# A change to a kernel

A Trainium2 kernel in Tile. Each change is traced through the code before it is run; then its result is given, and at the end why.

## The inputs

From the reference program:

~~~python
D_MODEL = 1024
BATCH = 1
SEQ = 1024
DEPTH = 1
DEC_BATCH = 8
DEC_SEQ = 1
PAST_LEN = 8192
PAGE_SIZE = 128
EXPAND = 2
D_INNER = EXPAND * D_MODEL
HEAD_DIM = 64
N_HEADS = D_INNER // HEAD_DIM
N_GROUPS = 8
HEADS_PER_GROUP = N_HEADS // N_GROUPS
D_STATE = 128
CONV_WIDTH = 4
CONV_DIM = D_INNER + 2 * N_GROUPS * D_STATE
CHUNK = 128
POOL_DIM = D_MODEL
POOL_WINDOWS = (2, 4, 8, 16)
N_POOL_GROUPS = len(POOL_WINDOWS)
POOL_GROUP_DIM = POOL_DIM // N_POOL_GROUPS
POOL_BUF = max(POOL_WINDOWS) - 1
D_FF = -(-8 * D_MODEL // (3 * 256)) * 256
IN_WIDTHS = (D_INNER, CONV_DIM, N_HEADS, POOL_DIM, D_MODEL, D_MODEL)
IN_DIM = sum(IN_WIDTHS)
EPS = 1e-6
kernel_name = 'hybrid_ssd_pool_gated_decoder_step'
_drawn_inputs = setup_inputs
def setup_inputs(seed: int = 0) -> dict:
    key = jax.random.key(seed)
    ks = jax.random.split(key, 24)
    f32 = jnp.float32
    nrm = lambda k, s, sc: jax.random.normal(k, s, f32) * sc
    gain = lambda k, n: 1.0 + nrm(k, (DEPTH, n), 0.05)
    dt0 = jnp.exp(jax.random.uniform(ks[10], (DEPTH, N_HEADS), f32, np.log(1e-3), np.log(1e-1)))
    return {
        'x_prompt': nrm(ks[0], (BATCH, SEQ, D_MODEL), 1.0),
        'x_sample': nrm(ks[1], (DEC_BATCH, DEC_SEQ, D_MODEL), 1.0),
        'state_conv': nrm(ks[2], (DEPTH, DEC_BATCH, CONV_WIDTH - 1, CONV_DIM), 1.0),
        'state_ssm': nrm(ks[3], (DEPTH, DEC_BATCH, N_HEADS, HEAD_DIM, D_STATE), 0.1),
        'state_pool': nrm(ks[4], (DEPTH, DEC_BATCH, POOL_BUF, POOL_DIM), 1.0),
        'norm_mix_pre': gain(ks[5], D_MODEL),
        'norm_mix_post': gain(ks[6], D_MODEL),
        'norm_ffn_pre': gain(ks[7], D_MODEL),
        'norm_ffn_post': gain(ks[8], D_MODEL),
        'w_in': nrm(ks[9], (DEPTH, D_MODEL, IN_DIM), D_MODEL ** -0.5),
        'conv_w': nrm(ks[11], (DEPTH, CONV_WIDTH, CONV_DIM), CONV_WIDTH ** -0.5),
        'conv_b': nrm(ks[12], (DEPTH, CONV_DIM), 0.01),
        'dt_bias': dt0 + jnp.log(-jnp.expm1(-dt0)),
        'a_log': jnp.log(jax.random.uniform(ks[13], (DEPTH, N_HEADS), f32, 1.0, 16.0)),
        'd_skip': 1.0 + nrm(ks[14], (DEPTH, N_HEADS), 0.1),
        'ssm_norm': gain(ks[15], D_INNER),
        'w_pool_group': nrm(ks[16], (DEPTH, N_POOL_GROUPS, POOL_GROUP_DIM, POOL_GROUP_DIM), POOL_GROUP_DIM ** -0.5),
        'pool_scale': 1.0 + nrm(ks[17], (DEPTH, POOL_DIM), 0.1),
        'w_branch_a': nrm(ks[18], (DEPTH, D_INNER, D_MODEL), D_INNER ** -0.5),
        'w_branch_b': nrm(ks[19], (DEPTH, POOL_DIM, D_MODEL), POOL_DIM ** -0.5),
        'w_out': nrm(ks[20], (DEPTH, D_MODEL, D_MODEL), D_MODEL ** -0.5),
        'w_ffn_in': nrm(ks[21], (DEPTH, D_MODEL, 2 * D_FF), D_MODEL ** -0.5),
        'w_ffn_out': nrm(ks[22], (DEPTH, D_FF, D_MODEL), D_FF ** -0.5),
    }
def setup_inputs(seed=0):
    import zlib
    import numpy as np
    out = dict(_drawn_inputs(seed))
    spreads = {}
    factors = {'conv_b': 3.791}
    for name, (base, spread) in spreads.items():
        noise = np.random.default_rng([zlib.crc32(name.encode()), seed]).standard_normal(out[name].shape)
        drawn = base * np.exp(spread * noise) if base else spread * noise
        out[name] = __import__('jax').numpy.asarray(drawn.astype(out[name].dtype))
    for name, factor in factors.items():
        out[name] = (out[name] * factor).astype(out[name].dtype)
    return out
~~~

## The kernel

This version passes the check below. Parts that the changes do not touch are left out, as marked.

~~~python
from contextlib import ExitStack
import concourse.bass as bass
import concourse.tile as tile
from concourse import mybir
from concourse.masks import make_identity
from concourse._compat import with_exitstack
F32 = mybir.dt.float32
F32R = mybir.dt.float32r
AF = mybir.ActivationFunctionType
ALU = mybir.AluOpType
AX = mybir.AxisListType
PSUM = bass.MemoryType.PSUM
DRAM = bass.MemoryType.DRAM
P = 128
SEQ = 1024
NS = 8
T = SEQ + NS
W = T // 3
KT = 8
TH = [slice(i * W, (i + 1) * W) for i in range(3)]
G = 8
R = 4
NCH = 8
EPS = 1e-6
UW = 1060
# ... lines 26 to 29 left out
TOK = (0, 128, 216)
LTH = (slice(0, 384), slice(384, 768), slice(768, T))
# ... lines 32 to 34 left out
Q = T // 4
QS = [slice(i * Q, (i + 1) * Q) for i in range(4)]
TOKQ = (0, 128, 130)
FILL = 4
UNITS = [u for i in range(FILL, NFF) for u in [(i, (0, 1))] + [(i - FILL, (1,))] * (i < 2 * FILL)]
PRODS = (("pj", "B11"), ("Sy", "B21"), ("pj", "T2"), ("T", "T1"), ("Sy", "B22"), ("pj", "T3"), ("pj", "T4"))
# ... lines 41 to 51 left out
PAIRS = ("ga0 u2 z0 u3 ga1 x0 z1 x1 b0 z2 c0 ga2 x2 z3 x3 z4 b1 c1 ga3 x4 z5 x5 gb0 b2 z6 c2 gb1 x6 x7 z7 b3 gb2 c3 gb3").split()
# ... lines 53 to 56 left out
PP_GSSM, PP_PSC, PP_CB, PP_CW, PP_D = 32, 48, 56, 88, 216
NPP = 232
WZ, WX, WB, WC, WU, WGA, WGB = 0, 16, 32, 40, 48, 56, 64
def schedule(main, side, at, extra=(), run=None):
    for n, _ in enumerate(main):
        for i, m in enumerate(extra):
            if m == n:
                run(i)
        for _ in range(at.count(n)):
            next(side, None)
    for _ in side:
        pass
def interleave(main, side, steps):
    for n, _ in enumerate(main):
        for _ in range(int((n + 1) * steps) - int(n * steps) if side is not None else 0):
            if next(side, StopIteration) is StopIteration:
                side = None
                break
    if side is not None:
        for _ in side:
            pass
@with_exitstack
def layer_kernel(ctx: ExitStack, tc: tile.TileContext, xT, wi, wdt, wpool, wbr, wo, wfi,
                 wff, wfo, pp, rows, prevc, prevp, sssm,
                 yT, o_conv, o_ssmp, o_ssms, o_poolp, o_pools):
    nc = tc.nc
    sync, act, dve, pool, pe = nc.sync, nc.scalar, nc.vector, nc.gpsimd, nc.tensor
    const = ctx.enter_context(tc.tile_pool(name="const", bufs=1))
    rp = ctx.enter_context(tc.tile_pool(name="rp", bufs=NR))
    wp = ctx.enter_context(tc.tile_pool(name="wp", bufs=2))
    dram = ctx.enter_context(tc.tile_pool(name="scr", bufs=1, space=DRAM))
    ps_ctx = ExitStack()
    ps = [ps_ctx.enter_context(tc.tile_pool(name="ps", bufs=2, space=PSUM))]
    xp_ctx = ExitStack()
# ... lines 91 to 98 stand in the diff
    def pair_base(name):
        kind = name.rstrip("0123456789")
        return {"ga": WGA, "gb": WGB, "u": WU, "x": WX, "z": WZ, "b": WB, "c": WC}[kind] + 2 * int(name[len(kind):])
    def want(key, src, n=1024, eng=dve, rows_=False, raw=None):
        plan.append((key, src if len(src.shape) == 2 else src.rearrange("p k c -> p (k c)"), n, eng, rows_, raw))
    def plan_weights():
        for blk in range(4):
            want(("in", WU + blk), wi[WU + blk], eng=pool if blk == 1 else dve)
        want(("pool", 0), wpool[0], 512)
        for n, name in enumerate(PAIRS):
            for i in range(2):
# ... lines 110 to 112 left out
        for s in range(3):
            for ob in range(KT):
                want(("br", s, ob), wbr[s, ob], eng=dve if s == 2 else pool)
        for i, (order, kept) in enumerate(WOUT):
# ... lines 117 to 122 left out
        for j, _ in UNITS:
# ... lines 124 to 129 left out
    def w_dma():
        i = stage["nd"]
        if i < len(plan):
            _, src, n, _, _, kind = plan[i]
            if kind == "big":
                raw = big(n, "wu")
            elif kind == "xp":
                raw = xp.tile([P, T], F32, name="wu", tag="x")[:, :n]
            else:
                raw = wp.tile([P, n], F32, name="wr", tag="wr", bufs=2)
            sync.dma_start(out=raw, in_=src)
            stage["raw"].append(raw)
            stage["nd"] += 1
    def w_split():
        i = stage["ns"]
        if i < len(plan) and plan[i][5] is None:
            _, _, n, eng, rows_, _ = plan[i]
            raw = stage["raw"].pop(0)
            if rows_:
                wh, wl = row(n, F32R, "wh"), row(n, F32R, "wl")
            else:
                wh = wp.tile([P, n], F32R, name="wh", tag="wh", bufs=2)
                wl = wp.tile([P, n], F32R, name="wl", tag="wl", bufs=2)
            act.copy(out=wh, in_=raw)
# ... lines 154 to 157 left out
    def load_w(*key):
# ... lines 159 to 164 left out
        return stage["split"].pop(i)
    def load_raw(*key):
# ... lines 167 to 170 left out
        raw = stage["raw"].pop(0)
        w_dma()
        return raw
    x_rows = [xp.tile([P, T], F32, name="xrow", tag="x") if k < 4 else row(name="xrow") for k in range(KT)]
    def load_x(th):
        for k in range(KT):
            sync.dma_start(out=x_rows[k][:, TH[th]], in_=xT[:, k, TH[th]])
# ... lines 178 to 186 left out
    act.dma_start(out=rbc, in_=rows.unsqueeze(0).broadcast_to([P, 64]))
# ... lines 188 to 191 left out
    eps4 = const.tile([P, 1], F32, name="eps4")
    dve.memset(eps4, 4 * EPS)
    ones = const.tile([P, P], F32, name="ones")
    dve.memset(ones, 1.0)
    ident = const.tile([P, P], F32, name="ident")
    make_identity(nc, ident)
    tri = const.tile([P, P], F32, name="tri")
    pool.affine_select(out=tri, in_=ones, pattern=[[1, P]], compare_op=ALU.is_ge, fill=0.0, base=0,
# ... lines 200 to 205 left out
    def pcol(base, i):
        return ppt[:, base + i:base + i + 1]
# ... lines 208 to 211 left out
    def sum_cols(bk, src, toks=TOK, c0=0):
        for i, off in enumerate(toks):
            pe.matmul(bk[:, c0 + i:c0 + i + 1], src[:, off:off + P], ones[:, 0:1], start=True, stop=True)
    def rstd_diag(bk, scale, epst, n=3):
        a = const.tile([P, 6], F32, name="na", tag="na", bufs=2)[:, :n]
        r = const.tile([P, 6], F32, name="nr", tag="nr", bufs=2)[:, :n]
        t = const.tile([P, 6], F32, name="nt", tag="nt", bufs=2)[:, :n]
        act.activation(out=r, in_=bk[:, 0:n], func=AF.Sqrt, scale=scale, bias=epst)
        dve.tensor_scalar(out=a, in0=bk[:, 0:n], scalar1=scale, scalar2=epst, op0=ALU.mult, op1=ALU.add)
        dve.reciprocal(out=r, in_=r)
        dve.tensor_tensor(out=t, in0=r, in1=r, op=ALU.mult)
        dve.scalar_tensor_tensor(out=t, in0=t, scalar=-0.5, in1=a, op0=ALU.mult, op1=ALU.mult)
        dve.scalar_tensor_tensor(out=r, in0=t, scalar=1.5, in1=r, op0=ALU.add, op1=ALU.mult)
        dgs = []
        dr = row(n * P, name="dg")
        for i in range(n):
            dg = dr[:, i * P:(i + 1) * P]
            dve.tensor_scalar(out=dg, in0=ident, scalar1=r[:, i:i + 1], scalar2=None, op0=ALU.mult)
            dgs.append(dg)
        return dgs
    def rstd_spread(dgs, toks=TOK, fence=None):
        ob = bank("T")
        for i, off in enumerate(toks):
            lo = toks[1] + P - off if i == 2 else 0
            mm = pe.matmul(ob[:, off + lo:off + P], ones, dgs[i][:, lo:P], start=True, stop=True)
        if fence is not None:
            fence.append(mm.ins)
        return ob[:, :toks[2] + P]
    def rstd_bank(bk, scale, eps):
        return rstd_spread(rstd_diag(bk, scale, eps))
    xh = [None] * KT
    xl = [None] * KT
    def in_squares(th):
        sacc = row(W, name="sacc0")
        for k in range(KT):
            if k == 0:
                act.activation(out=sacc, in_=x_rows[k][:, TH[th]], func=AF.Square)
            else:
                sq = row(W, name="sq")
                act.activation(out=sq, in_=x_rows[k][:, TH[th]], func=AF.Square)
                (pool if th else dve).tensor_tensor(out=sacc, in0=sacc, in1=sq, op=ALU.add)
        return sacc
    def in_rstd(sacc):
        bk = bank("T")
        sum_cols(bk, sacc)
        return rstd_diag(bk, 1.0 / 1024, eps1)
    def in_scale(th, rB):
        los = []
        sl = TH[th]
        for k in range(KT):
            if th == 0:
                xh[k] = row(dt=F32R, name="xh")
                xl[k] = row(dt=F32R, name="xl")
            with tc.issue_after(los[k - 2]) if k >= 2 else ExitStack():
                dve.scalar_tensor_tensor(out=x_rows[k][:, sl], in0=x_rows[k][:, sl], scalar=pcol(PP_G1, k),
                                         in1=rB, op0=ALU.mult, op1=ALU.mult)
            hi = act.copy(out=xh[k][:, sl], in_=x_rows[k][:, sl])
            lo = dve.tensor_tensor(out=xl[k][:, sl], in0=x_rows[k][:, sl], in1=xh[k][:, sl], op=ALU.subtract)
            los.append(lo.ins)
# ... lines 271 to 273 left out
    def in_units(wts, th, mids=()):
        pts = [bank("pj")[:, :W] for _ in wts]
        for k in range(KT):
            bs = slice(k * P, (k + 1) * P)
            for pt, (wh, wl) in zip(pts, wts):
                last = mm3(pt, wh[:, bs], wl[:, bs], xh[k][:, TH[th]], xl[k][:, TH[th]], k == 0, k == KT - 1)
# ... lines 280 to 283 left out
    def in_unit(wt, th):
        return in_units([wt], th)[0]
    def load_in(blk):
        return load_w("in", blk)
    s_yb = dram.tile([KT, P, T], F32, name="s_yb")
# ... lines 289 to 291 left out
    def pool_proj(gi, first=False):
# ... lines 293 to 299 left out
        def evac(kb, th, pt):
            act.copy(out=us[kb][:, 16 + th * W:16 + (th + 1) * W], in_=pt)
# ... lines 302 to 325 left out
    def pool_group(gi, us):
        w = 2 << gi
        ds = []
        for kb in range(2):
            blk = 2 * gi + kb
            U = us[kb]
# ... lines 332 to 340 left out
            a, st, i = U, 1, 0
# ... lines 342 to 369 left out
    def pool_mix(gi, dh, dl, wts=None):
        wh, wl = wts or load_w("pool", gi)
        for ob in range(2):
            blk = 2 * gi + ob
            yb = row(name="yb")
# ... lines 375 to 381 left out
    dtT = const.tile([P, 9, 32], F32, name="dtT")
    wend = const.tile([P, 8, 32], F32, name="wend")
    acT = const.tile([P, 8, 32], F32, name="acT")
    cd = const.tile([P, 8, 32], F32, name="cd")
    dts = const.tile([P, 2, P], F32, name="dts")
    s_ac = dram.tile([8, 32, P], F32, name="s_ac")
    s_ea = dram.tile([8, 32, P], F32, name="s_ea")
# ... lines 389 to 404 left out
        return act.copy(out=d4[:, TH[th]], in_=pt[:, :W]).ins
    def dt_phase(cp):
        pd = bank("T")
        for c in range(9):
            cs = slice(c * P, (c + 1) * P) if c < 8 else slice(T - P, T)
            pe.matmul(pd[:, c * 32:(c + 1) * 32], d4[:, cs], id4, start=True, stop=True)
        x3 = row(288, name="dx")
        xv = x3.rearrange("p (c h) -> p c h", h=32)
# ... lines 413 to 446 left out
        act.copy(out=acf, in_=b1[:, 0:256])
# ... lines 448 to 475 left out
        for r2 in range(2):
# ... lines 477 to 515 left out
    s_z = dram.tile([16, P, T], F32, name="s_z")
# ... lines 517 to 520 left out
    def prep1(i):
# ... lines 522 to 543 left out
        w = wp.tile([P, 1024], F32R, name=n_, tag=n_, bufs=2)
        act.copy(out=w[:, a_], in_=src)
        dve.tensor_tensor(out=w[:, b_], in0=src, in1=w[:, a_], op=ALU.subtract)
        ring1.append(w)
    def two_(ap):
        return ap.rearrange("p (b c) -> p b c", b=2)
    def pair_rows(name):
        if name[0] in "uxbc":
            o = 16 if name[0] == "u" else 3
            rs = [row(UW, name="U") for _ in range(2)]
            for r_ in rs:
                pool.memset(r_[:, 0:o], 0.0)
        else:
            o = 0
            rs = [row(name="Z" if name[0] == "z" else "gt") for _ in range(2)]
# ... lines 559 to 561 left out
    for n, name in enumerate(PAIRS):
        items1 += [(name, pi) for pi in range(7)]
        if n in MIXES:
            items1.append(("m", MIXES[n]))
    def product1(i):
        name, pi = items1[i]
        if name == "m":
            w = ring1.pop(0)
            gi, hl = pend.pop(0)
# ... lines 571 to 576 left out
        w = ring1.pop(0)
# ... lines 578 to 581 left out
        for b_ in range(2):
            cs = slice(b_ * Q, b_ * Q + Q)
            o = pt[:, b_ * 512:b_ * 512 + Q]
            for k in range(4):
                h, l = operand1(PROD1[pi], k)
                wh_, wl_ = w[:, k * P:(k + 1) * P], w[:, 512 + k * P:512 + (k + 1) * P]
                pe.matmul(o, wh_, h[:, cs], start=first and k == 0, stop=False, skip_group_check=True)
                pe.matmul(o, wh_, l[:, cs], start=False, stop=False, skip_group_check=True)
                pe.matmul(o, wl_, h[:, cs], start=False, stop=k == 3, skip_group_check=True)
        v = pt.rearrange("p (b c) -> p b c", b=2)[:, :, :Q]
        if pi == 0:
            act.copy(out=q22, in_=v)
        elif pi == 1:
            dve.tensor_tensor(out=q12, in0=q22, in1=v, op=ALU.add)
        elif pi == 2:
            act.copy(out=q11, in_=v)
        elif pi == 3:
            dve.tensor_tensor(out=q22, in0=q12, in1=v, op=ALU.add)
        elif pi == 4:
            dve.tensor_tensor(out=q22, in0=q22, in1=v, op=ALU.add)
        elif pi == 5:
# ... lines 603 to 605 left out
    def conv(U, S, cb):
# ... lines 607 to 609 left out
        act.activation(out=S[:, :CW], in_=U[:, 0:CW], func=AF.Identity, scale=tap(0), bias=hcw[:, cb:cb + 1])
        for k in range(1, 4):
            dve.scalar_tensor_tensor(out=S[:, :CW], in0=U[:, k:k + CW], scalar=tap(k), in1=S[:, :CW], op0=ALU.mult, op1=ALU.add)
            if k < 3:
                yield
        act.activation(out=U[:, 0:CW], in_=S[:, :CW], func=AF.Tanh)
        yield
        dve.scalar_tensor_tensor(out=S[:, :CW], in0=U[:, 0:CW], scalar=1.0, in1=S[:, :CW], op0=ALU.add, op1=ALU.mult)
    def spots(U):
        return U[:, SOFF:SOFF + 32].rearrange("p (b k) -> p b k", k=4)
    def finish_pair(name, rs):
        kind = name.rstrip("0123456789")
        n = int(name[len(kind):])
        if kind == "u":
            pend.append((n, pool_split(pool_group(n, rs))))
        elif kind in "xbc":
            if kind == "x":
                src = [(n, 2), (n, 3)]
                cbs, dst = (2 * n, 2 * n + 1), s_x
            else:
                src = [(2 * n, "bc".index(kind)), (2 * n + 1, "bc".index(kind))]
                cbs = tuple((16 if kind == "b" else 24) + 2 * n + j for j in range(2))
                dst = s_b if kind == "b" else s_c
            pv_ = const.tile([P, 2, NS, 3], F32, name="pvx", tag="pvx", bufs=1)
            cs_ = const.tile([P, 2, 27], F32, name="csx", tag="csx", bufs=1)
            nw = const.tile([P, 2, NS], F32, name="nwx", tag="nwx", bufs=1)
            for j in range(2):
                sync.dma_start(out=pv_[:, j], in_=prevc[src[j][0]][:, src[j][1]])
            for j in (1, 0):
                U = rs[j]
                pool.tensor_copy(out=nw[:, j], in_=U[:, 3 + SEQ:3 + T])
                pool.tensor_copy(out=spots(U)[:, :, 0:3], in_=pv_[:, j])
                pool.tensor_copy(out=spots(U)[:, :, 3], in_=nw[:, j])
                pool.tensor_copy(out=cs_[:, j].rearrange("p (b k) -> p b k", k=3),
                                 in_=U[:, SEQ - 1:SEQ + 35].rearrange("p (b k) -> p b k", k=4)[:, :, 1:4])
                S = row(UW, name="S")
                yield from conv(U, S, cbs[j])
                sync.dma_start(out=dst[2 * n + j], in_=S[:, :CW])
                if j:
                    yield
            for j in range(2):
                sync.dma_start(out=o_conv[src[j][0]][:, src[j][1]], in_=cs_[:, j])
            yield
        elif kind == "z":
            for j in (1, 0):
                t = row(name="tz")
                act.activation(out=t, in_=rs[j], func=AF.Tanh, scale=0.5)
                yield
                dve.scalar_tensor_tensor(out=rs[j], in0=t, scalar=1.0, in1=rs[j], op0=ALU.add, op1=ALU.mult)
                sync.dma_start(out=s_z[2 * n + j], in_=rs[j])
                yield
        else:
            for j in (1, 0):
                act.activation(out=rs[j], in_=rs[j], func=AF.Tanh, scale=0.5)
                sync.dma_start(out=(s_ga if kind == "ga" else s_gb)[2 * n + j], in_=rs[j])
                yield
# ... lines 666 to 674 left out
    ps_ctx.close()
    ps_ctx = ExitStack()
    ps[0] = ps_ctx.enter_context(tc.tile_pool(name="ps1", bufs=2, space=PSUM))
    x_rows.clear()
    pend = [(1, pool_split(pool_group(1, us1)))]
# ... lines 680 to 682 left out
    def step_tail():
        while tails and next(tails[0], StopIteration) is StopIteration:
            tails.pop(0)
    s_y = dram.tile([16, P, T], F32, name="s_y")
    s_bc = dram.tile([G, 2, NS * P], F32, name="s_bc")
    SRC = ([s_yb[k] for k in range(8)], [s_y[k] for k in range(8)], [s_y[8 + k] for k in range(8)])
    ops = [[None] * 8 for _ in range(3)]
# ... lines 690 to 693 left out
    def split_op(s, k):
        r_ = raws.pop((s, k))
        h = row(dt=F32R, name="qh")
        l = row(dt=F32R, name="ql")
        if s == 0:
            act.copy(out=h, in_=r_)
            dve.tensor_tensor(out=l, in0=r_, in1=h, op=ALU.subtract)
        else:
            gain = pcol(PP_GSSM, 8 * s - 8 + k)
            act.activation(out=h, in_=r_, func=AF.Copy, scale=gain)
            dve.scalar_tensor_tensor(out=l, in0=r_, scalar=gain, in1=h, op0=ALU.mult, op1=ALU.subtract)
        ops[s][k] = (h, l)
    for i, (name, pi) in enumerate(items1):
# ... lines 707 to 710 left out
        if i == len(items1) - 6:
            t2.clear()
# ... lines 713 to 715 left out
        elif i == len(items1) - 3:
# ... lines 717 to 720 left out
        elif i == len(items1) - 2:
            t43.clear()
            for k in range(4, 7):
                split_op(0, k)
                fetch(0, k + 1)
        if name != "m" and pi == 6:
            tails.append(finish_pair(name, pair["rows"]))
            if name == PAIRS[1]:
                dt_phase2(an)
    while tails:
        step_tail()
    pair.clear()
    xp_ctx.close()
# ... lines 734 to 739 stand in the diff
    sp = ssd_ctx.enter_context(tc.tile_pool(name="sp", bufs=2))
    ssacc = const.tile([P, T], F32, name="ssacc")
    rBs = ssacc
    srd = [None]
    def ssm_rms(th, step):
        if step == 0:
            bk = bank("T")
            sum_cols(bk, ssacc[:, TH[th]])
            srd[0] = rstd_diag(bk, 1.0 / 2048, eps4)
        else:
            act.copy(out=ssacc[:, TH[th]], in_=rstd_spread(srd[0]))
    grp = [dict() for _ in range(G)]
    def load_group(g):
        for key, src in (("B", s_b[g]), ("C", s_c[g]), ("x0", s_x[2 * g]), ("x1", s_x[2 * g + 1])):
            grp[g][key] = row(UW, name="S" + key)
            sync.dma_start(out=grp[g][key][:, :CW], in_=src)
    def b4x(ap, n):
# ... lines 757 to 903 stand in the diff
    mh = [None] * 8
    ml = [None] * 8
    s_ma = dram.tile([KT, P, T], F32, name="s_ma")
    s_mb = dram.tile([KT, P, T], F32, name="s_mb")
    def part(rows_, name, q4, k):
        i = q4 * 2 + k // 4
        if rows_[i] is None:
            rows_[i] = row(dt=F32R, name=name)
        return rows_[i][:, k % 4 * Q:k % 4 * Q + Q]
    def branch(s):
        for ob in range(KT):
            wh, wl = load_w("br", s, ob)
            if s == 2:
                gt, ma, mb = (big(name=n_) for n_ in ("gl", "ma", "mb"))
                for r_, d_ in ((gt, s_ga), (ma, s_ma), (mb, s_mb)):
                    sync.dma_start(out=r_, in_=d_[ob])
                sls = QS
            else:
                gt = row(name="gl")
                if s == 0:
# ... lines 924 to 933 stand in the diff
                    pts[i] = bank("pj")[:, :sl.stop - sl.start]
                bs = slice(k * P, (k + 1) * P)
                h, l = ops[s][k]
                mm3(pts[i], wh[:, bs], wl[:, bs], h[:, sl], l[:, sl], k == 0, k == 7)
            def evac(i):
                sl, pt = sls[i], pts[i]
                g_ = gt[:, sl]
                if s == 0:
                    dve.scalar_tensor_tensor(out=g_, in0=g_, scalar=1.0, in1=pt, op0=ALU.add, op1=ALU.mult)
                elif s == 1:
                    act.copy(out=g_, in_=pt)
                else:
                    m_ = ma[:, sl]
                    dve.tensor_tensor(out=m_, in0=m_, in1=pt, op=ALU.add)
                    dve.scalar_tensor_tensor(out=g_, in0=g_, scalar=1.0, in1=rBs[:, sl], op0=ALU.add, op1=ALU.mult)
                    dve.tensor_tensor(out=m_, in0=m_, in1=g_, op=ALU.mult)
                    pool.tensor_tensor(out=m_, in0=m_, in1=mb[:, sl], op=ALU.add)
# ... lines 951 to 958 stand in the diff
                    if ob == KT - 1:
                        ops[s][k] = None
                        if k == 0:
                            fetch(s + 1, 0)
# ... lines 963 to 969 stand in the diff
                yield
            else:
# ... lines 972 to 992 stand in the diff
    xr = {}
    keep = {}
    H2 = 2 * Q
    def chunk(c):
        return slice(c * H2, (c + 1) * H2)
    def load_xr(c):
        xr[c] = []
        for i in range(4):
            r_ = row(name="xr")
            sync.dma_start(out=r_.rearrange("p (o t) -> p o t", o=2), in_=xT[:, 2 * i:2 * i + 2, chunk(c)])
            xr[c].append(r_)
    def sq_add(src, sl, first, eng=pool):
        if first:
            act.activation(out=sacc[:, sl], in_=src, func=AF.Square)
        else:
            q = big(sl.stop - sl.start, "sq")
            act.activation(out=q, in_=src, func=AF.Square)
            eng.tensor_tensor(out=sacc[:, sl], in0=sacc[:, sl], in1=q, op=ALU.add)
    def sum_diag(c):
        bk = bank("T")
        for p in range(2):
            sum_cols(bk, sacc[:, QS[2 * c + p]], TOKQ, 3 * p)
        return rstd_diag(bk, 1.0 / 1024, eps1, 6)
    def spread(dgs):
        return [rstd_spread(dgs[3 * p:3 * p + 3], TOKQ) for p in range(2)]
    def wout_pass(c):
        order, kept = WOUT[c]
        for i, ob in enumerate(order):
            wh, wl = keep.pop(ob) if ob in keep else load_w("wo", c, ob)
# ... lines 1022 to 1025 left out
            dst = mo[c][ob // 2][:, ob % 2 * H2:ob % 2 * H2 + H2]
            for p in range(2):
                pt = bank("pj")[:, :Q]
                for k in range(KT):
                    bs = slice(k * P, (k + 1) * P)
                    mm3(pt, wh[:, bs], wl[:, bs], part(mh, "", 2 * c + p, k), part(ml, "", 2 * c + p, k),
                        k == 0, k == KT - 1)
                act.copy(out=dst[:, QS[p]], in_=pt)
                sq_add(dst[:, QS[p]], QS[2 * c + p], i == 0, dve if i == KT - 1 or WSQ[2 * c + p] else pool)
                yield
    B = [{}, {}]
    def operand(c, name, k):
        if name in ("B11", "B12"):
            rs, o = B[c][name], k
        elif name in ("B22", "B21"):
            rs, o = B[c]["B2"][k // 2], k % 2 * 2 + (name == "B22")
        else:
            rs, o = B[c]["T"][k // 2 * 2 + (name in ("T2", "T4"))], k % 2 + 2 * (name in ("T3", "T4"))
        return tuple(r_[:, o * Q:(o + 1) * Q] for r_ in rs)
    def pair(name):
        return row(dt=F32R, name=name + "h"), row(dt=F32R, name=name + "l")
    def post_norm(c):
        dgs = sum_diag(c)
        yield
        rb = spread(dgs)
        for i in range(4):
            r_ = mo[c][i]
            for o in range(2):
                for p in range(2):
                    ap = r_[:, (2 * o + p) * Q:(2 * o + p + 1) * Q]
                    dve.scalar_tensor_tensor(out=ap, in0=ap, scalar=pcol(PP_GPOST, 2 * i + o), in1=rb[p],
# ... lines 1057 to 1062 left out
            yield
        del xr[c]
        dgs = sum_diag(c)
        yield
        rb = spread(dgs)
        B[c].update(B11=pair("b11"), B2=[pair("b2") for _ in range(2)], T=[pair("bt") for _ in range(4)])
        if c == 0:
            B[c]["B12"] = pair("b12")
# ... lines 1071 to 1074 left out
        def split(h, l, src, eng=dve):
            act.copy(out=h, in_=src)
            eng.tensor_tensor(out=l, in0=src, in1=h, op=ALU.subtract)
        def norm(i):
            for o in range(2):
                for p in range(2):
                    ap = mo[c][i][:, (2 * o + p) * Q:(2 * o + p + 1) * Q]
                    dve.scalar_tensor_tensor(out=ap, in0=ap, scalar=pcol(PP_GFFN, 2 * i + o), in1=rb[p],
                                             op0=ALU.mult, op1=ALU.mult)
        for i in range(2):
            norm(i)
            for name, p in (("B11", 0), ("B12", 1)):
                if name in B[c]:
                    split(two(B[c][name][0], i), two(B[c][name][1], i), halves(i, p))
        yield
        for i in range(2):
            norm(2 + i)
            split(*B[c]["B2"][i], mo[c][2 + i])
        yield
        ts = {}
        for n, (i, j) in enumerate(((0, 0), (0, 1), (1, 0), (1, 1)) if c == 0 else ((0, 0), (1, 0), (0, 1), (1, 1))):
            if j == 0:
                ts[i] = (big(name="tt"), big(name="tt"))
            ta, tb = (two(r_, j) for r_ in ts[i])
            if j == 0:
                dve.tensor_tensor(out=ta, in0=halves(i, 1), in1=halves(i, 0), op=ALU.subtract)
                dve.tensor_tensor(out=tb, in0=halves(2 + i, 1), in1=ta, op=ALU.subtract)
            else:
                dve.tensor_tensor(out=ta, in0=halves(2 + i, 1), in1=halves(i, 1), op=ALU.subtract)
                dve.tensor_tensor(out=tb, in0=halves(2 + i, 0), in1=two(ts[i][1], 0), op=ALU.subtract)
            for n_ in (1, 0):
                h, l = B[c]["T"][2 * i + n_]
                split(two(h, j), two(l, j), (ta, tb)[n_], pool if n_ in TPOOL[c][j] else dve)
            if n % 2 or c == 0:
                yield
        mo[c] = None
    s_act = dram.tile([NFF, P, T], F32, name="s_act")
    def fill_units():
        for j in range(FILL):
# ... lines 1114 to 1116 left out
            for i, (wh, wl) in enumerate(wgt):
                for p in range(2):
                    pt = bank("pj")[:, :Q]
                    for k in range(KT):
                        bs = slice(k * P, (k + 1) * P)
                        h, l = operand(0, f"B{k // 4 + 1}{p + 1}", k % 4)
                        mm3(pt, wh[:, bs], wl[:, bs], h, l, k == 0, k == KT - 1)
# ... lines 1124 to 1127 left out
                    yield
            sync.dma_start(out=s_act[j][:, chunk(0)], in_=wk[:, 0:H2])
        del B[0]["B12"]
    ring = []
    sums = {}
    def prep(u, pi):
# ... lines 1134 to 1137 left out
        lo_, hi_ = slice(0, 512), slice(512, 1024)
        if pi == 0:
            src = g_[:, lo_]
        elif pi == 1:
            src = g_[:, hi_]
        elif pi == 2:
# ... lines 1144 to 1146 left out
        elif pi == 3:
            src = s_[:, lo_]
        elif pi == 4:
            src = s_[:, hi_]
            dve.tensor_tensor(out=src, in0=g_[:, hi_], in1=src, op=ALU.subtract)
        elif pi == 5:
            src = s_[:, lo_]
            dve.tensor_tensor(out=src, in0=g_[:, lo_], in1=u_[:, lo_], op=ALU.subtract)
        else:
            src = u_[:, hi_]
            del sums[u]
        t = (u * 7 + pi) % 3
        if t == 2:
            w = row(1024, F32R, "wx")
        else:
            n_ = ("wh", "wl")[t]
            w = wp.tile([P, 1024], F32R, name=n_, tag=n_, bufs=2)
        act.copy(out=w[:, lo_], in_=src)
        dve.tensor_tensor(out=w[:, hi_], in0=src, in1=w[:, lo_], op=ALU.subtract)
        ring.append(w)
    slots = [(u, pi) for u in range(len(UNITS)) for pi in range(7)]
    work = {}
    def product(i):
        u, pi = slots[i]
        j, cs = UNITS[u]
        tag, bname = PRODS[pi]
        w = ring.pop(0)
        for c in cs:
# ... lines 1175 to 1177 left out
            pt = bank("Sy"[c] if tag == "Sy" else tag)[:, :Q]
# ... lines 1179 to 1210 left out
        act.copy(out=h, in_=raw)
# ... lines 1212 to 1248 left out
    def finish(sl, toks):
# ... lines 1250 to 1255 left out
        bk = bank("T")
# ... lines 1257 to 1261 left out
        for ob in range(KT):
# ... lines 1263 to 1285 left out
        for _ in ffn_out(s):
# ... lines 1287 to 1290 left out
    side = None
    for sl, toks in zip(LTH, ((0, 128, 256), (0, 128, 256), LTOK)):
        interleave(ffn_out(s, (sl,), True), side, 1)
        side = finish(sl, toks)
    for _ in side:
# ... lines 1296 to 1363 left out
~~~

## The check

Each version is built for the chip and then run in the instruction-level simulator with its race detector on. The run must end, and the outputs must be finite and agree with the reference within bounds. A version can fail by a data race, a semaphore race, a deadlock, NaN or inf, wrong values, a read of memory that it has not written, or a refusal by the build. The simulator fills memory that was never written with NaN and refuses most reads of bytes that still belong to an earlier tile. Tile gives a tile its slot at its first write; tiles of one tag take their slots in the order in which the code first writes them, while other ready work may be reordered; a deadlock over slots is found when the kernel is built. The race detector takes semaphore waits and drains, with what follows from them, as order. Queue order serves between TensorE's matmuls and transposes, except in the row-tile case below; on another engine it does not order a compute instruction's write after an earlier compute instruction's read, whatever the distance. It also counts as data races, when nothing orders them, two engines on one PSUM bank and 32-partition quadrant, reads included; two matmuls from different row tiles of one tiling mode into one bank and quadrant; and two Pool instructions in which different Q7 cores both read or both write the same 16 partitions, the cores being counted from each operand's start partition. A wait on an engine's compute instruction covers its earlier compute instructions. Most reads of SBUF or PSUM bytes last written under another tensor's name are refused, padding included.

## Change 1, to the kernel above

~~~diff
--- before.py
+++ after.py
@@ -91,8 +91,9 @@
     xp = xp_ctx.enter_context(tc.tile_pool(name="xp", bufs=4))
     def row(n=T, dt=F32, name="row"):
         return rp.tile([P, n], dt, name=name, tag="R")
+    BANKS = [{"pj": 4, "T": 2, "S": 1, "y": 1}]
     def bank(tag):
-        return ps[0].tile([P, 512], F32, name=tag, tag=tag, bufs={"pj": 4, "T": 2, "S": 1, "y": 1}[tag])
+        return ps[0].tile([P, 512], F32, name=tag, tag=tag, bufs=BANKS[0][tag])
     def dbank():
         return ps[0].tile([P, 1024], F32, name="dj", tag="dj", bufs=3)
     plan = []
@@ -734,6 +735,7 @@
     ps_ctx.close()
     ps_ctx = ctx.enter_context(ExitStack())
     ps[0] = ps_ctx.enter_context(tc.tile_pool(name="ps2", bufs=2, space=PSUM))
+    BANKS[0] = {"pj": 3, "T": 2, "S": 1, "y": 2}
     xh[:], xl[:] = [None] * KT, [None] * KT
     split_op(0, 7)
     ssd_ctx = ExitStack()
@@ -757,147 +759,187 @@
         return ap.unsqueeze(2).broadcast_to([P, ap.shape[1], n])
     def samples(S):
         return S[:, SOFF:SOFF + 32].rearrange("p (b k) -> p b k", k=4)[:, :, 0]
-    def ssd(g):
+    def v3(t):
+        return t.rearrange("p (b n) -> p b n", n=P)
+    def group_start(g):
         d = grp[g]
-        SB, SC, SX = d["B"], d["C"], (d["x0"], d["x1"])
         tb = bank("T")
         bcs = sp.tile([P, 2, NS], F32, name="bcs", tag="bcs", bufs=1)
-        for i, S in enumerate((SB, SC)):
-            pool.tensor_copy(out=bcs[:, i], in_=samples(S))
+        for i, k in enumerate("BC"):
+            pool.tensor_copy(out=bcs[:, i], in_=samples(d[k]))
         pe.transpose(tb[:16, 0:P], bcs.rearrange("p a b -> p (a b)"), ident)
         bcr = sp.tile([16, P], F32, name="bcr", tag="bcr", bufs=1)
         act.copy(out=bcr, in_=tb[:16, 0:P])
         sync.dma_start(out=s_bc[g].rearrange("a (b n) -> (a b) n", n=P), in_=bcr)
-        Y = [row(name="Y") for _ in range(2)]
+        d["h"] = None
+    pairs = [(g, q) for g in range(G) for q in range(NCH // 2)]
+    cur = {}
+    def decay(n):
+        g, q = pairs[n]
         hs = slice(4 * g, 4 * g + 4)
-        pend = [None, None]
-        hst = [None]
-        eA = [None]
-        def stage1(c):
-            cs = slice(c * P, (c + 1) * P)
-            tb = bank("T")
-            pe.transpose(tb[:, 0:P], SB[:, cs], ident)
-            pe.transpose(tb[:, P:2 * P], SX[0][:, cs], ident)
-            pe.transpose(tb[:, 2 * P:3 * P], SX[1][:, cs], ident)
-            pe.matmul(tb[:, 3 * P:], SB[:, cs], SC[:, cs], start=True, stop=True)
-            BT = sp.tile([P, P], F32, name="BT", tag="BT")
-            act.copy(out=BT, in_=tb[:, 0:P])
-            xv = tb[:, P:3 * P].rearrange("p (r q) -> p r q", r=R)
-            xdt = sp.tile([P, R, 64], F32, name="xdt", tag="xdt")
-            dve.tensor_tensor(out=xdt, in0=xv, in1=b4x(dtT[:, c, hs], 64), op=ALU.mult)
-            wx = sp.tile([P, R, 64], F32, name="wx", tag="wx")
-            dve.tensor_tensor(out=wx, in0=xv, in1=b4x(wend[:, c, hs], 64), op=ALU.mult)
-            CB = sp.tile([P, P], F32, name="CB", tag="CB")
-            dve.tensor_tensor(out=CB, in0=tb[:, 3 * P:], in1=tri, op=ALU.mult)
-            E = sp.tile([P, R, P], F32, name="E", tag="E", bufs=3)
-            sync.dma_start(out=E, in_=s_ac[c, hs].unsqueeze(0).broadcast_to([P, R, P]))
+        E = row(1024, name="E").rearrange("p (c r i) -> p c r i", c=2, r=R)
+        for j in range(2):
+            sync.dma_start(out=E[:, j], in_=s_ac[2 * q + j, hs].unsqueeze(0).broadcast_to([P, R, P]))
+        for j in range(2):
             for h in range(R):
-                act.activation(out=E[:, h], in_=E[:, h], func=AF.Relu, scale=-1.0,
-                               bias=acT[:, c, 4 * g + h:4 * g + h + 1])
-            act.activation(out=E, in_=E, func=AF.Exp, scale=-1.0)
-            dve.tensor_tensor(out=E, in0=E, in1=CB.unsqueeze(1).broadcast_to([P, R, P]), op=ALU.mult)
-            if c % 2 == 0:
-                eA[0] = sp.tile([P, 2, 2, P], F32, name="eA", tag="eA")
-                for r2 in range(2):
-                    for c2 in range(2):
-                        sync.dma_start(out=eA[0][r2 * 64:(r2 + 1) * 64, :, c2],
-                                       in_=s_ea[c + c2, hs].rearrange("(a r) i -> r a i", r=2)[r2].unsqueeze(0)
-                                       .broadcast_to([64, 2, P]))
-            return BT, xdt, wx, eA[0], E
-        def stage2(c, BT, xdt, wx, eA, E):
-            hT = hst[0]
-            if c % 2 == 0:
-                pend[1] = bank("y")
-            yb = pend[1]
+                act.activation(out=E[:, j, h], in_=E[:, j, h], func=AF.Relu, scale=-1.0,
+                               bias=acT[:, 2 * q + j, 4 * g + h:4 * g + h + 1])
+            act.activation(out=E[:, j], in_=E[:, j], func=AF.Exp, scale=-1.0)
+        eA = sp.tile([P, 2, 2, P], F32, name="eA", tag="eA", bufs=2)
+        for r2 in range(2):
+            for c2 in range(2):
+                sync.dma_start(out=eA[r2 * 64:(r2 + 1) * 64, :, c2],
+                               in_=s_ea[2 * q + c2, hs].rearrange("(a r) i -> r a i", r=2)[r2].unsqueeze(0)
+                               .broadcast_to([64, 2, P]))
+        cur[n] = {"E": E, "eA": eA}
+    def stage1(n, j):
+        g, q = pairs[n]
+        d, u = grp[g], cur[n]
+        c = 2 * q + j
+        hs = slice(4 * g, 4 * g + 4)
+        cs = slice(c * P, (c + 1) * P)
+        tb = bank("T")
+        pe.transpose(tb[:, 0:P], d["B"][:, cs], ident)
+        pe.transpose(tb[:, P:2 * P], d["x0"][:, cs], ident)
+        pe.transpose(tb[:, 2 * P:3 * P], d["x1"][:, cs], ident)
+        pe.matmul(tb[:, 3 * P:], d["B"][:, cs], d["C"][:, cs], start=True, stop=True)
+        BT = sp.tile([P, P], F32, name="BT", tag="BT", bufs=3)
+        act.copy(out=BT, in_=tb[:, 0:P])
+        xv = tb[:, P:3 * P].rearrange("p (r q) -> p r q", r=R)
+        wx = sp.tile([P, R, 64], F32, name="wx", tag="wx", bufs=3)
+        dve.tensor_tensor(out=wx, in0=xv, in1=b4x(wend[:, c, hs], 64), op=ALU.mult)
+        xdt = sp.tile([P, R, 64], F32, name="xdt", tag="xdt", bufs=4)
+        dve.tensor_tensor(out=xdt, in0=xv, in1=b4x(dtT[:, c, hs], 64), op=ALU.mult)
+        CB = sp.tile([P, P], F32, name="CB", tag="CB", bufs=2)
+        dve.tensor_tensor(out=CB, in0=tb[:, 3 * P:], in1=tri, op=ALU.mult)
+        E = u["E"][:, j]
+        dve.tensor_tensor(out=E, in0=E, in1=CB.unsqueeze(1).broadcast_to([P, R, P]), op=ALU.mult)
+        u[j] = BT, wx, xdt
+    def stage2(n, j):
+        g, q = pairs[n]
+        d, u = grp[g], cur[n]
+        c = 2 * q + j
+        hs = slice(4 * g, 4 * g + 4)
+        BT, wx, xdt = u[j]
+        hT, eA = d["h"], u["eA"]
+        sb = bank("S")
+        pe.matmul(sb[:, :256], BT, wx.rearrange("p r q -> p (r q)"), start=True, stop=True)
+        for a in range(2 if c else 0):
+            pe.matmul(sb[:, (2 + a) * P:(3 + a) * P], hT[:, 2 * a:2 * a + 2, :].rearrange("p r q -> p (r q)"),
+                      d["C"][:, c * P:(c + 1) * P], start=True, stop=True)
+        if j == 1:
+            yb = bank("y")
             yv = yb.rearrange("p (a c i) -> p a c i", a=2, c=2)
-            sb = bank("S")
-            pe.matmul(sb[:, :256], BT, wx.rearrange("p r q -> p (r q)"), start=True, stop=True)
-            for a in range(2 if c else 0):
-                pe.matmul(sb[:, (2 + a) * P:(3 + a) * P], hT[:, 2 * a:2 * a + 2, :].rearrange("p r q -> p (r q)"),
-                          SC[:, c * P:(c + 1) * P], start=True, stop=True)
-            for h in range(R):
-                o = yv[(h % 2) * 64:(h % 2) * 64 + 64, h // 2, c % 2, :]
-                pe.matmul(o, xdt[:, h, :], E[:, h, :], start=True, stop=True)
-            sv = sb[:, :256].rearrange("p (r q) -> p r q", r=R)
-            hn = sp.tile([P, R, 64], F32, name="hT", tag="hT")
-            if c == 0:
-                act.copy(out=hn, in_=sv)
-            else:
-                pool.tensor_tensor(out=hn, in0=hT, in1=b4x(cd[:, c, hs], 64), op=ALU.mult)
-                dve.tensor_tensor(out=hn, in0=hn, in1=sv, op=ALU.add)
-            hst[0] = hn
-            if c:
-                dve.tensor_tensor(out=eA[:, :, c % 2], in0=eA[:, :, c % 2],
-                                  in1=sb[:, 2 * P:].rearrange("p (a i) -> p a i", a=2), op=ALU.mult)
-            if c % 2 == 1:
-                for a in range(2):
-                    s2 = slice((c - 1) * P, (c + 1) * P)
-                    dve.scalar_tensor_tensor(out=Y[a][:, s2], in0=SX[a][:, s2], scalar=pcol(PP_D, 2 * g + a),
-                                             in1=yb[:, a * 256:(a + 1) * 256], op0=ALU.mult, op1=ALU.add)
-                    c2 = 1 if c == 1 else 0
-                    s2 = slice((c - 1 + c2) * P, (c + 1) * P)
-                    pool.tensor_tensor(out=Y[a][:, s2], in0=Y[a][:, s2],
-                                       in1=eA[:, a, c2:].rearrange("p c i -> p (c i)"), op=ALU.add)
-        bc = []
-        dst = {}
-        def v3(t):
-            return t.rearrange("p (b n) -> p b n", n=P)
-        def decode(a, step):
-            hp = 2 * g + a
-            if step == 0:
-                if a == 0:
-                    for i in range(2):
-                        bc.append(row(1024, name="bc"))
-                        sync.dma_start(out=bc[i], in_=s_bc[g, i].unsqueeze(0).broadcast_to([P, 1024]))
-                st = row(1024, name="st")
-                sync.dma_start(out=v3(st), in_=sssm[hp])
-                dx = sp.tile([P, NS], F32, name="dx", tag="dx", bufs=1)
-                dve.tensor_tensor(out=dx, in0=samples(SX[a]), in1=dts[:, 0, hp * 8:hp * 8 + 8], op=ALU.mult)
-                tmp = row(1024, name="tmp") if a == 0 else bc[0]
-                pool.tensor_tensor(out=v3(tmp), in0=v3(bc[0]), in1=b4x(dx, P), op=ALU.mult)
-                dve.tensor_tensor(out=v3(st), in0=v3(st), in1=b4x(dts[:, 1, hp * 8:hp * 8 + 8], P), op=ALU.mult)
-                dst[a] = (st, tmp)
-            elif step == 1:
-                st, tmp = dst[a]
-                dve.tensor_tensor(out=st, in0=st, in1=tmp, op=ALU.add)
-                sync.dma_start(out=o_ssms[hp], in_=v3(st))
-                pool.tensor_tensor(out=tmp, in0=st, in1=bc[1], op=ALU.mult)
-            else:
-                st, tmp = dst.pop(a)
-                ys = sp.tile([P, NS], F32, name="ys", tag="ys", bufs=1)
-                dve.reduce_sum(out=ys, in_=v3(tmp), axis=AX.X)
-                dve.scalar_tensor_tensor(out=Y[a][:, SEQ:T], in0=samples(SX[a]), scalar=pcol(PP_D, hp), in1=ys,
-                                         op0=ALU.mult, op1=ALU.add)
-        st1 = {}
-        for u in range(2 * NCH + 2):
-            if u % 2 == 0 and u < 2 * NCH:
-                st1[u // 2] = stage1(u // 2)
-            if u >= 3 and u % 2 == 1:
-                c = (u - 3) // 2
-                stage2(c, *st1.pop(c))
-            if u in (4, 6, 8, 10, 12, 14):
-                decode(int(u >= 10), (u - 4) // 2 % 3)
-            if u == 14 and g + 1 < G:
-                load_group(g + 1)
-            if u == 15:
-                for a in range(2):
-                    d[f"z{a}"] = row(name="Z")
-                    sync.dma_start(out=d[f"z{a}"], in_=s_z[2 * g + a])
-            if u < 2 * NCH + 1:
-                yield
-        sync.dma_start(out=o_ssmp[g], in_=hst[0].rearrange("p r q -> p (r q)"))
+            for i in range(2):
+                for h in range(R):
+                    o = yv[(h % 2) * 64:(h % 2) * 64 + 64, h // 2, i, :]
+                    pe.matmul(o, u[i][2][:, h, :], u["E"][:, i, h], start=True, stop=True)
+        sv = sb[:, :256].rearrange("p (r q) -> p r q", r=R)
+        hn = sp.tile([P, R, 64], F32, name="hT", tag="hT")
+        if c == 0:
+            act.copy(out=hn, in_=sv)
+        else:
+            pool.tensor_tensor(out=hn, in0=hT, in1=b4x(cd[:, c, hs], 64), op=ALU.mult)
+            dve.tensor_tensor(out=hn, in0=hn, in1=sv, op=ALU.add)
+            dve.tensor_tensor(out=eA[:, :, j], in0=eA[:, :, j],
+                              in1=sb[:, 2 * P:].rearrange("p (a i) -> p a i", a=2), op=ALU.mult)
+        d["h"] = hn
+        if j == 1:
+            if q == 0:
+                d["Y"] = [row(name="Y") for _ in range(2)]
+            Y = d["Y"]
+            for a in range(2):
+                s2 = slice((c - 1) * P, (c + 1) * P)
+                dve.scalar_tensor_tensor(out=Y[a][:, s2], in0=d[f"x{a}"][:, s2], scalar=pcol(PP_D, 2 * g + a),
+                                         in1=yb[:, a * 256:(a + 1) * 256], op0=ALU.mult, op1=ALU.add)
+                c2 = 1 if c == 1 else 0
+                s2 = slice((c - 1 + c2) * P, (c + 1) * P)
+                pool.tensor_tensor(out=Y[a][:, s2], in0=Y[a][:, s2],
+                                   in1=eA[:, a, c2:].rearrange("p c i -> p (c i)"), op=ALU.add)
+            del cur[n]
+    def decode(g, a, step):
+        d = grp[g]
+        hp = 2 * g + a
+        X = samples(d[f"x{a}"])
+        if step == 0:
+            if a == 0:
+                d["bc"] = []
+                for i in range(2):
+                    d["bc"].append(row(1024, name="bc"))
+                    sync.dma_start(out=d["bc"][i], in_=s_bc[g, i].unsqueeze(0).broadcast_to([P, 1024]))
+            bc = d["bc"]
+            st = row(1024, name="st")
+            sync.dma_start(out=v3(st), in_=sssm[hp])
+            dx = sp.tile([P, NS], F32, name="dx", tag="dx", bufs=1)
+            dve.tensor_tensor(out=dx, in0=X, in1=dts[:, 0, hp * 8:hp * 8 + 8], op=ALU.mult)
+            tmp = row(1024, name="tmp") if a == 0 else bc[0]
+            pool.tensor_tensor(out=v3(tmp), in0=v3(bc[0]), in1=b4x(dx, P), op=ALU.mult)
+            dve.tensor_tensor(out=v3(st), in0=v3(st), in1=b4x(dts[:, 1, hp * 8:hp * 8 + 8], P), op=ALU.mult)
+            d["st"] = st, tmp
+        elif step == 1:
+            st, tmp = d["st"]
+            dve.tensor_tensor(out=st, in0=st, in1=tmp, op=ALU.add)
+            sync.dma_start(out=o_ssms[hp], in_=v3(st))
+            pool.tensor_tensor(out=tmp, in0=st, in1=d["bc"][1], op=ALU.mult)
+        else:
+            st, tmp = d.pop("st")
+            ys = sp.tile([P, NS], F32, name="ys", tag="ys", bufs=1)
+            dve.reduce_sum(out=ys, in_=v3(tmp), axis=AX.X)
+            dve.scalar_tensor_tensor(out=d["Y"][a][:, SEQ:T], in0=X, scalar=pcol(PP_D, hp), in1=ys,
+                                     op0=ALU.mult, op1=ALU.add)
+            if a == 1:
+                del d["bc"]
+    def load_z(g):
+        d = grp[g]
+        sync.dma_start(out=o_ssmp[g], in_=d["h"].rearrange("p r q -> p (r q)"))
+        d["Z"] = [row(name="Z") for _ in range(2)]
+        for a in range(2):
+            sync.dma_start(out=d["Z"][a], in_=s_z[2 * g + a])
+        for k in ("B", "C", "x0", "x1", "h"):
+            del d[k]
+    def group_end(g):
+        Y, Z = grp[g]["Y"], grp[g]["Z"]
         for a in range(2):
             blk = 2 * g + a
-            dve.tensor_tensor(out=Y[a], in0=Y[a], in1=d[f"z{a}"], op=ALU.mult)
+            dve.tensor_tensor(out=Y[a], in0=Y[a], in1=Z[a], op=ALU.mult)
             sync.dma_start(out=s_y[blk], in_=Y[a])
             if blk == 0:
                 act.activation(out=ssacc, in_=Y[a], func=AF.Square)
             else:
-                q = row(name="q")
-                act.activation(out=q, in_=Y[a], func=AF.Square)
-                pool.tensor_tensor(out=ssacc, in0=ssacc, in1=q, op=ALU.add)
-        d.clear()
-        yield
+                act.activation(out=Z[a], in_=Y[a], func=AF.Square)
+                pool.tensor_tensor(out=ssacc, in0=ssacc, in1=Z[a], op=ALU.add)
+        grp[g].clear()
+    def ssd_all():
+        N = len(pairs)
+        decay(0)
+        for n in range(N + 2):
+            g, q = pairs[min(n, N - 1)]
+            if n < N and q == 0:
+                group_start(g)
+            if n + 1 < N:
+                decay(n + 1)
+            if n < N:
+                stage1(n, 0)
+            yield
+            if 1 <= n <= N:
+                stage2(n - 1, 0)
+            if n < N and q >= 1:
+                decode(g, (2 * q - 2) // 3, (2 * q - 2) % 3)
+            if n >= 2 and pairs[n - 2][1] == 3:
+                group_end(pairs[n - 2][0])
+            yield
+            if n < N:
+                stage1(n, 1)
+            if n < N and q == 2 and g + 1 < G:
+                load_group(g + 1)
+            yield
+            if 1 <= n <= N:
+                stage2(n - 1, 1)
+                if pairs[n - 1][1] == 3:
+                    load_z(pairs[n - 1][0])
+            if n < N and q >= 1:
+                decode(g, (2 * q - 1) // 3, (2 * q - 1) % 3)
+            yield
     lp = []
     def big(n=T, name="big", dt=F32):
         return lp[0].tile([P, n], dt, name=name, tag="big")
@@ -924,10 +966,6 @@
                     sync.dma_start(out=gt, in_=s_gb[ob])
                 sls = TH
             pts = [None] * len(sls)
-            if s == 2 and ob == 0:
-                for th in range(3):
-                    ssm_rms(th, 0)
-                    ssm_rms(th, 1)
             def mms(i, k):
                 sl = sls[i]
                 if k == 0:
@@ -951,8 +989,7 @@
                     hi, lo = part(mh, "mh", i, ob), part(ml, "ml", i, ob)
                     act.activation(out=hi, in_=m_, func=AF.Copy, scale=0.5)
                     dve.scalar_tensor_tensor(out=lo, in0=m_, scalar=0.5, in1=hi, op0=ALU.mult, op1=ALU.subtract)
-            edge = ob == 0 or ob == KT - 1
-            if edge and s < 2 or ob == 0:
+            if s < 2 and ob in (0, KT - 1):
                 for k in range(8):
                     for i in range(len(sls)):
                         mms(i, k)
@@ -963,7 +1000,7 @@
                         if k < 7:
                             fetch(s + 1, k + 1)
                         split_op(s + 1, k)
-                    if k in (2, 5):
+                    if k in (1, 2, 4, 5, 7):
                         yield
                 for i in range(len(sls)):
                     evac(i)
@@ -972,21 +1009,41 @@
                 for i in range(len(sls)):
                     for k in range(8):
                         mms(i, k)
+                        if k == 3:
+                            yield
+                    if s == 2 and ob == 0 and i < 3:
+                        ssm_rms(i, 0)
+                    if s == 2 and ob == 0:
+                        if i == 2:
+                            for th in range(3):
+                                ssm_rms(th, 1)
+                            for i_ in range(3):
+                                evac(i_)
+                        elif i == 3:
+                            evac(3)
+                        yield
+                        continue
                     evac(i)
                     yield
             if s < 2:
                 sync.dma_start(out=(s_mb, s_ma)[s][ob], in_=gt)
-    def chain(g0, g1):
-        for g in range(g0, g1):
-            yield from ssd(g)
     load_group(0)
-    interleave(branch(0), chain(0, 4), 3.4)
-    interleave(branch(1), chain(4, 8), 3.4)
+    side = ssd_all()
+    for s, steps in ((0, 1.46), (1, 1.4)):
+        for n, _ in enumerate(branch(s)):
+            for _ in range(int((n + 1) * steps) - int(n * steps)):
+                next(side, None)
+        for _ in side if s else ():
+            pass
     ssd_ctx.close()
     lp.append(ctx.enter_context(tc.tile_pool(name="lp", bufs=4)))
     for _ in branch(2):
         pass
     ops.clear()
+    ps_ctx.close()
+    ps_ctx = ctx.enter_context(ExitStack())
+    ps[0] = ps_ctx.enter_context(tc.tile_pool(name="ps3", bufs=2, space=PSUM))
+    BANKS[0] = {"pj": 4, "T": 2, "S": 1, "y": 1}
     s_h = dram.tile([KT, P, T], F32, name="s_h")
     sacc = ssacc
     mo = [[None] * 4, [None] * 4]
~~~

### Trace

1. Hunks in order.
   - `BANKS` replaces the literal bank dict.
   - After `ps2` opens, `BANKS[0] = {"pj": 3, "T": 2, "S": 1, "y": 2}`.
   - `ssd(g)` becomes `group_start`, `decay`, `stage1`, `stage2`, `decode`, `load_z`, `group_end` and `ssd_all`. `E` moves from `sp` to a row of tag "R". The `xdt`·`E` matmuls of both chunks move to j == 1. The `q` row goes, and `Z[a]` holds the square.
   - `branch`: the early `ssm_rms` block is removed, `edge` is narrowed to s < 2, and the yields change.
   - In the non-edge arm, ob 0 of branch 2 defers its evacuations and calls `ssm_rms` between thirds.
   - The driver uses ratios 1.46 and 1.4, and drains the side only when s is 1.
   - After branch 2, `ps2` closes and `ps3` opens with 4, 2, 1, 1.

2. PSUM space. Each tile is [P, 512] F32, 2048 bytes, one bank. `ps2` needs 3+2+1+2 = 8 banks and `ps3` needs 4+2+1+1 = 8. The Trainium skill's PSUM page gives 8 banks per partition, so both fit.

3. Is a fourth "pj" bank demanded in branch 2, ob 0? i = 0, 1, 2 take three banks. At i == 2, `for i_ in range(3): evac(i_)` comes before `mms(3, 0)`, so the fourth request finds released banks. In branches 0 and 1, `sls = TH` asks for three. Closed.

4. `stage2` order at a middle trip, n = 6 (g 1, q 2). `stage2(5, 0)` reads `u[0]` and `cur[5]["E"]`, made by `decay(5)` at n = 4 and `stage1(5, ·)` at n = 5. Four `xdt` tiles can be live before `stage2(5, 1)` uses both of pair 5: (5,0), (5,1), (6,0), (6,1). `bufs=4` covers them. `BT` and `wx` with 3: (5,1), (6,0) and (6,1) are live at `stage1(6, 1)`, since `stage2(5, 0)` has used (5,0). Three fit.

5. Does `eA` with 2 buffers suffice? At n = 6 `decay(7)` writes the `eA` of pair 7 while pair 5 and pair 6 are still to be consumed: `stage2(5, 1)` runs in the fourth segment of n = 6. So three are live at the first write of pair 7's tile. That write is a DMA on the sync queue. The waiting DMA is freed only by `stage2(5, ·)` on DVE and Pool. Their operands come from `stage1(5, ·)` and from E and eA of pair 5, whose DMAs are earlier on the queue. No printed instruction that pair 5 needs lies behind pair 7's `eA` DMA, since stage2 issues no DMA. The slot wait therefore resolves; this closes as a stall.

6. Row slots. At n + 1 loads, E can be live for three pairs, beside 4 group inputs, 2 Y, the decode rows, 4 inputs of the next group and 16 operand rows. `NR` is in lines left out, so the total cannot be compared with the limit. A deadlock remains possible but is not shown.

7. Group life. `d["Y"]` is first made in `stage2(4g, 1)`, at n = 4g+1. `decode(g, 0, 2)` first uses it at n = 4g+2, and `decode(g, 1, 2)` at n = 4g+3. `load_z(g)` comes at n = 4g+4 after the last `stage2`, and `group_end(g)` at n = 4g+5. No key is read after its `del`. Closed.

8. When does `group_end(g)` write `s_y`? Each n has four segments, so the call number of segment 2 of n is 4n + 2. For g = 3, `pairs[n - 2]` is pair 15 at n = 17, so `sync.dma_start(out=s_y[blk], in_=Y[a])` for blocks 6 and 7 is issued in call 70. For g = 7, n = 33, so blocks 14 and 15 come in call 134.

9. How many calls have run when branch 0 fetches those blocks? An edge ob yields at k in (1, 2, 4, 5, 7) plus once after evacuation: 6. A middle ob yields twice for each of three i: 6. Eight obs give 48, and int(48 × 1.46) = 70. So call 70 comes only after the final yield.

10. The fetches come earlier. In ob 7, `fetch(s + 1, k + 1)` runs before the yield of its k. At k = 5 the yields so far are 42 + 3 = 45, so int(65.7) = 65 calls have run, and `fetch(1, 6)` is issued. At k = 6 there are 46 yields, int(67.16) = 67 calls, and `fetch(1, 7)` is issued. `SRC[1][6]` and `SRC[1][7]` are `s_y[6]` and `s_y[7]`, whose only printed write is in call 70. The fetch body is left out, but `raws.pop((s, k))` in `split_op` and the name `SRC` fix its source.

11. Did the replaced schedule have this? There, 24 yields at 3.4 gave int(23 × 3.4) = 78 calls before k = 6, against 4 × 18 = 72 for four groups. The last write preceded the last fetches. At k = 5 it was 22 × 3.4 = 74, also past 72. The change removes that margin.

12. Can Tile restore the order? Dependencies are taken from accesses in traced order; a read traced before the write gets no wait on it, only the later write waits for the read. The bytes of `s_y[6]` and `s_y[7]` have no earlier writer under that name. The read meets never-written DRAM.

13. Branch 1 at k = 5: 45 × 1.4 is 63, so at most 133 calls have run, and `fetch(2, 6)` reads `s_y[14]` before call 134. The same fault recurs by one call. At k = 6, 64 more calls give 134, so `s_y[15]` is in time.

14. `ssm_rms` in branch 2. `srd = [None]` has one place, and `srd[0] = rstd_diag(...)` is set for i = 0, 1, 2 before any step 1. Then `rstd_spread(srd[0])` for th 0, 1 and 2 uses only the diagonals of the last third. Tokens 0 to 687 are scaled by other tokens' factors: finite but wrong. Coming later, this is a second certain fault.

15. Ranking. Met first, on every schedule, is the DRAM read of `s_y[6]` before any write, during the last ob of branch 0. The wrong scale of step 14 follows much later. NaN would follow from the unwritten bytes if the read were let through; a slot deadlock cannot be excluded because `NR` is left out. The forecast is a read of memory never written.

Verdict before the run: it reads memory that it has not written, or goes out of bounds (chance of passing: 3 in 100).

### Result

The version produced NaN or inf.

~~~text
NonfiniteError: s_y_1017 has 132096 nan elements, 100%
~~~

## Trying a fix

Steps 8 to 10 found it: the message's 132096 elements are 128 × 1032, one whole `s_y` block, fetched before call 70. A repair must complete 70 calls within 45 yields; raising the first ratio does so. Step 14's single `srd` place needs mending too.

~~~diff
--- before.py
+++ after.py
@@ -743,12 +743,12 @@
     ssacc = const.tile([P, T], F32, name="ssacc")
     rBs = ssacc
-    srd = [None]
+    srd = [None] * 3
     def ssm_rms(th, step):
         if step == 0:
             bk = bank("T")
             sum_cols(bk, ssacc[:, TH[th]])
-            srd[0] = rstd_diag(bk, 1.0 / 2048, eps4)
+            srd[th] = rstd_diag(bk, 1.0 / 2048, eps4)
         else:
-            act.copy(out=ssacc[:, TH[th]], in_=rstd_spread(srd[0]))
+            act.copy(out=ssacc[:, TH[th]], in_=rstd_spread(srd[th]))
     grp = [dict() for _ in range(G)]
     def load_group(g):
@@ -1030,5 +1030,5 @@
     load_group(0)
     side = ssd_all()
-    for s, steps in ((0, 1.46), (1, 1.4)):
+    for s, steps in ((0, 1.56), (1, 1.4)):
         for n, _ in enumerate(branch(s)):
             for _ in range(int((n + 1) * steps) - int(n * steps)):
~~~

int(45 × 1.56) = 70 puts blocks 6 and 7 before their fetches. Branch 0 ends at 74 calls, and 63 more in branch 1 pass call 134 before `fetch(2, 6)`. Each third keeps its own diagonals. The new risk is row slots: three "dg" rows stay live, and the last ob of branch 0 meets other SSD phases, though these hold at most 15 rows against 16 before. A pass is likely. Chance of passing: 85 in 100.

The patched version passed the check.

The run confirms the raised ratio and the `srd` hunk together; neither was tested alone, and the patched version was not run on a chip. The patch cures the fault and keeps the change except for its first ratio, 1.46. "63 more" is false: in floating point int(45 × 1.4) is 62, and 74 + 62 = 136 still passes 134. "A repair must complete 70 calls" is too strong: later fetches would serve too.

## Why change 1 failed

Tile takes dependencies from the access history in traced order, so the producer's call has to be traced before the consumer's fetch; no wait can reach forward to a later write. The ratio 3.4 of the original driver kept that order. A value needed after the next one is made needs its own place, as with `srd`. A chip would be harmed too: the generated program reads `s_y` before the write, so stale DRAM enters the branch operands (not run).

The trace in hindsight. The forecast was right: a read of never-written `s_y`, reported as NaN. Steps 8 to 10 decided it.

Step 13 is false in "The same fault recurs by one call": in floating point 45 × 1.4 falls just under 63, so int gives 62 and 132 calls, two short of 134. Its finding that block 14 is read too early stands. Step 1's "between thirds" is also wrong: branch 2 runs over the quarters `QS`, and `ssm_rms(i, 0)` follows each of the first three quarters. Step 4 is false in that `stage2(5, 0)` reads `cur[5]["E"]`: `u["E"]` is read only under `if j == 1:`, so by `stage2(5, 1)`. Its buffer counts stand.

Step 6 rested on the left-out `NR`, and step 10, like the patch's count of calls before the fetches, on the left-out fetch body. The build completed, which agrees with step 5 and settles the slot-deadlock doubt of step 6 for that schedule; the patched version's schedule built as well.

Step 14's second fault stands in the code but was masked by NaN (not run alone). The patched version lacks it: `srd = [None] * 3` keeps the diagonals of each third.

To carry over. When yields or step ratios of interleaved generators change, recount for each tile or DRAM block that one generator writes and another reads whether the write is traced before the read, since Tile makes no read wait for a write traced after it.
